# A change to a kernel

A Trainium2 kernel in Tile. Each change is traced through the code before it is run; then its result is given, and at the end why.

## The inputs

From the reference program:

~~~python
D_MODEL = 1024
BATCH = 1
SEQ = 1024
DEPTH = 1
A_HEADS = 8
A_HEAD_DIM = 64
A_QK = A_HEADS * 2 * A_HEAD_DIM
A_V = A_HEADS * 2 * A_HEAD_DIM
Q_BLOCK = 128
M_HEADS = 4
M_INNER = D_MODEL
M_HEAD_DIM = M_INNER // M_HEADS
CONV_WIDTH = 4
CHUNK = 64
NUM_BUCKETS = 32
MAX_DISTANCE = 128
D_FF = 4 * D_MODEL
N_IN = 2 * A_QK + A_V + 4 * M_INNER + 2 * M_HEADS + 2 * D_MODEL
EPS = 1e-6
kernel_name = "hybrid_diffattn_mlstm_gated_block"
_drawn_inputs = setup_inputs
def setup_inputs(seed: int = 0) -> dict:
    key = jax.random.key(seed)
    ks = jax.random.split(key, 24)
    nrm = lambda k, shape, sc: jax.random.normal(k, shape, jnp.float32) * sc
    gain = lambda k, shape: 1.0 + 0.02 * jax.random.normal(k, shape, jnp.float32)
    return {
        "x": nrm(ks[0], (BATCH, SEQ, D_MODEL), 1.0),
        "c": nrm(ks[1], (BATCH, D_MODEL), 1.0),
        "w_ada": nrm(ks[2], (DEPTH, D_MODEL, 6 * D_MODEL), 0.5 * D_MODEL ** -0.5),
        "b_ada": nrm(ks[3], (DEPTH, 6 * D_MODEL), 0.02),
        "norm_mix_g": gain(ks[4], (DEPTH, D_MODEL)),
        "norm_ffn_g": gain(ks[5], (DEPTH, D_MODEL)),
        "w_in": nrm(ks[6], (DEPTH, D_MODEL, N_IN), D_MODEL ** -0.5),
        "b_igate": nrm(ks[7], (DEPTH, M_HEADS), 0.1),
        "b_fgate": jnp.linspace(3.0, 6.0, M_HEADS, dtype=jnp.float32)[None, :] + nrm(ks[8], (DEPTH, M_HEADS), 0.1),
        "qn_g": gain(ks[9], (DEPTH, A_HEAD_DIM)),
        "kn_g": gain(ks[10], (DEPTH, A_HEAD_DIM)),
        "lam_qk": nrm(ks[11], (DEPTH, 4, A_HEAD_DIM), 0.1),
        "subln_g": gain(ks[12], (DEPTH, 2 * A_HEAD_DIM)),
        "rel_table": nrm(ks[13], (NUM_BUCKETS, A_HEADS), 0.5),
        "conv_w": nrm(ks[14], (DEPTH, CONV_WIDTH, 2 * M_INNER), CONV_WIDTH ** -0.5),
        "conv_b": nrm(ks[15], (DEPTH, 2 * M_INNER), 0.02),
        "mhn_g": gain(ks[16], (DEPTH, M_HEAD_DIM)),
        "w_a": nrm(ks[17], (DEPTH, A_V, D_MODEL), A_V ** -0.5),
        "w_m": nrm(ks[18], (DEPTH, M_INNER, D_MODEL), M_INNER ** -0.5),
        "w_out": nrm(ks[19], (DEPTH, D_MODEL, D_MODEL), D_MODEL ** -0.5),
        "w_ff1": nrm(ks[20], (DEPTH, D_MODEL, D_FF), D_MODEL ** -0.5),
        "w_ff2": nrm(ks[21], (DEPTH, D_FF, D_MODEL), D_FF ** -0.5),
    }
def setup_inputs(seed=0):
    import zlib
    import numpy as np
    out = dict(_drawn_inputs(seed))
    spreads = {}
    factors = {'norm_mix_g': 8.0,
     'norm_ffn_g': 6.206,
     'b_igate': 64.0,
     'qn_g': 8.0,
     'kn_g': 8.0,
     'lam_qk': 6.873,
     'subln_g': 32.024,
     'rel_table': 2.852,
     'conv_b': 64.0,
     'mhn_g': 34.288}
    for name, (base, spread) in spreads.items():
        noise = np.random.default_rng([zlib.crc32(name.encode()), seed]).standard_normal(out[name].shape)
        drawn = base * np.exp(spread * noise) if base else spread * noise
        out[name] = __import__('jax').numpy.asarray(drawn.astype(out[name].dtype))
    for name, factor in factors.items():
        out[name] = (out[name] * factor).astype(out[name].dtype)
    return out
~~~

## The kernel

This version passes the check below. Parts that the changes do not touch are left out, as marked.

~~~python
import math
from contextlib import ExitStack
import concourse.bass as bass
import concourse.tile as tile
from concourse import mybir
from concourse._compat import with_exitstack
F32 = mybir.dt.float32
F32R = mybir.dt.float32r
BF16 = mybir.dt.bfloat16
AF = mybir.ActivationFunctionType
ALU = mybir.AluOpType
AX = mybir.AxisListType
PSUM = bass.MemoryType.PSUM
DRAM = bass.MemoryType.DRAM
P = 128
S = 1024
D = 1024
NT = S // P
KT = D // P
AH = 8
MH = 4
# ... lines 22 to 37 left out
):
# ... lines 39 to 41 left out
    cp = ctx.enter_context(tc.tile_pool(name="cp", bufs=1))
    dp = ctx.enter_context(tc.tile_pool(name="dp", bufs=1, space=DRAM))
    wp = ctx.enter_context(tc.tile_pool(name="wp", bufs=2))
# ... lines 45 to 48 left out
    def wt(tag, shape, name, dt=F32):
        return sp.tile(shape, dt, name=name, tag=tag, bufs=BUFS[tag])
# ... lines 51 to 58 left out
    mv_d = dp.tile([S, D], F32, name="mv_d")
# ... lines 60 to 100 left out
    emn = cp.tile([P, NT, MH], F32, name="emn")
    wk = cp.tile([P, 3, 2, MH], F32, name="wk")
    at = cp.tile([P, 3, 2, MH], F32, name="at")
    dec = cp.tile([P, 2, MH], F32, name="dec")
    turn = [0]
    def split_lo(dst, src, hi, pool=None):
# ... lines 107 to 109 left out
        return (nc.gpsimd if pool else nc.vector).tensor_tensor(dst, src, hi.bitcast(F32), op=ALU.subtract)
    def load_w(parts, n, pool=None, factor=None):
        hi = wp.tile([P, 2048], F32R, name="w_hi", tag="wh")
        lo = wp.tile([P, 2048], F32R, name="w_lo", tag="wl")
        for q, (src, sel) in enumerate(parts):
            st = wp.tile([P, 1024], F32, name="w_st", tag="ws", bufs=2)
            m = src.shape[1]
            nc.sync.dma_start(st.rearrange("p (n c) -> p n c", n=m), src)
            sv = st.rearrange("p (n c) -> p n c", n=m)
# ... lines 119 to 133 left out
    class ActX:
        def __init__(self, name):
            self.t = [[xp.tile([P, 4, S], F32R, name=f"{name}{r}{i}", tag="x") for i in range(2)] for r in range(2)]
        def at(self, k, t0, n):
            return tuple(self.t[r][k // 4][:, k % 4, t0:t0 + n] for r in range(2))
    class ActY:
# ... lines 140 to 142 left out
        def at(self, k, t0, n):
            return self.h[k][:, t0:t0 + n], self.l[k][:, t0:t0 + n]
# ... lines 145 to 150 left out
    def next_w(more=True):
        ahead()
        w = plan.pop(0)[0]
        if more:
# ... lines 155 to 160 left out
    def proj_feat(a, w, o, c0, t0, n=512):
        for k in range(KT):
            bh, bl = a.at(k, t0, n)
            mm3(o, w[0][:, k, c0:c0 + P], w[1][:, k, c0:c0 + P], bh, bl, k == 0, k == KT - 1)
    def feat_steps(a, get_w, c0, t0, tag, out):
        box = []
        def step(q):
            if not q:
                box.append(bank(tag, "ps"))
            w = get_w()
            for k in range(q * KT // 2, (q + 1) * KT // 2):
                bh, bl = a.at(k, t0, 512)
                mm3(box[0], w[0][:, k, c0:c0 + P], w[1][:, k, c0:c0 + P], bh, bl, k == 0, k == KT - 1)
            if q == 2 - 1:
                out(box[0])
        return [lambda q=q: step(q) for q in range(2)]
    def tok_steps(a, get_w, j, tag, out):
        box = []
        def step(t, q):
            if not box:
                box.append(bank(tag, "ps"))
            w = get_w()
            for k in range(q * KT // 1, (q + 1) * KT // 1):
                ah, al = a.at(k, (j + t) * P, P)
                mm3(box[0][:, t * 256:(t + 1) * 256], ah, al, w[0][:, k, :], w[1][:, k, :], k == 0, k == KT - 1)
            if t and q == 1 - 1:
                out(box[0])
        return [lambda t=t, q=q: step(t, q) for t in range(2) for q in range(1)]
    def once(load):
        box = []
        def get():
            if not box:
                box.append(load())
            return box[0]
        return get
    def rsqrt(dst, src, n, scale):
        nc.vector.tensor_scalar(dst, src, scale, EPS, op0=ALU.mult, op1=ALU.add)
        nc.gpsimd.tensor_tensor(dst, dst, nhalf[:, 0:n], op=ALU.pow)
    def rsqrt_newton(dst, src, n, scale):
        nt = cp.tile([P, 2, 16], F32, name="nt", tag="nt", bufs=2)
        aa, tt = nt[:, 0, 0:n], nt[:, 1, 0:n]
        nc.vector.tensor_scalar(aa, src, scale, EPS, op0=ALU.mult, op1=ALU.add)
        nc.scalar.activation(dst, aa, AF.Ln)
        nc.scalar.activation(dst, dst, AF.Exp, scale=-0.5)
        nc.vector.tensor_tensor(tt, dst, dst, op=ALU.mult)
        nc.vector.scalar_tensor_tensor(tt, tt, -0.5, aa, op0=ALU.mult, op1=ALU.mult)
        nc.vector.scalar_tensor_tensor(dst, tt, 1.5, dst, op0=ALU.add, op1=ALU.mult)
    def run(steps):
        for f in steps:
            f()
    def weave(main, filler):
        done = 0
        for i, f in enumerate(main):
            f()
            want = (i + 1) * len(filler) // len(main)
            run(filler[done:want])
            done = want
    load = [0.0, 0.0]
    def busy(n):
        load[0] += n
    def passed(n):
        load[:] = [max(0.0, v - n) for v in load]
    def pick(pool=None, n=1):
        if pool is None:
            pool = load[1] + 3 * n < load[0] + n
        load[int(pool)] += 3 * n if pool else n
# ... lines 227 to 231 left out
    def parts(dst, src, pool=None, n=1):
        nc.scalar.activation(dst[0], src, AF.Copy)
        split_lo(dst[1], src, dst[0], pick(pool, n))
    def mm_block(ps, a, b, first):
        for k in range(4):
            (ah, al), (bh, bl) = a(k), b(k)
            for r, (p, q) in enumerate(((ah, bh), (ah, bl), (al, bh))):
# ... lines 239 to 243 left out
    def ws_tile():
        return wp.tile([P, 1024], F32, name="w_st", tag="ws", bufs=2)
    def w_tile():
        wturn[0] += 1
        return wp.tile([P, 2048], F32R, name="w_op", tag="wh" if wturn[0] % 2 else "wl")
    B = {}
    class Group:
# ... lines 251 to 264 left out
        def load_first(self):
            st = ws_tile().rearrange("p (k c) -> p k c", k=KT)
            nc.sync.dma_start(st, self.w[:, self.cs[0]:self.cs[0] + P].rearrange("(k p) c -> p k c", p=P))
            t = w_tile().rearrange("p (s r k c) -> p s r k c", s=2, r=2, k=4)
            for s in range(2):
                self.operand(1 + s, t[:, s], st[:, s * 4:s * 4 + 4, :])
# ... lines 271 to 274 left out
        def load(self):
            st, n, (c0, c1) = [], self.n, self.cs
            for q in range(2):
                w = self.w[q * 512:(q + 1) * 512]
                if n == P:
                    v = self.raw().rearrange("p (k c) -> p k c", k=4)
                    vs = [v[:, :, 0:P], v[:, :, P:2 * P]]
                    if c1 == c0 + P:
                        nc.sync.dma_start(v, w[:, c0:c0 + 256].rearrange("(k p) c -> p k c", p=P))
                        st.append(vs)
                        continue
                else:
                    vs = [self.raw().rearrange("p (k c) -> p k c", k=4) for _ in range(2)]
                for v, c in zip(vs, (c0, c1)):
                    nc.sync.dma_start(v, w[:, c:c + n].rearrange("(k p) c -> p k c", p=P))
                st.append(vs)
            self.st = st
        def weights(self, order):
            (a11, a21), (a12, a22) = self.st
            n, p = self.n // P, self.pool
            for q, i in enumerate(order):
                if n == 2:
                    t = w_tile().rearrange("p (r k c) -> p r k c", r=2, k=4)
                else:
                    if q % 2 == 0:
                        t2 = w_tile().rearrange("p (s r k c) -> p s r k c", s=2, r=2, k=4)
                    t = t2[:, q % 2]
                src = {1: a11, 2: a12, 4: a22, 5: a21, 6: a11, 3: a12, 7: None}[i]
                if i == 7:
                    src = self.s3()
                    sub(src, a11, a21, *p, n=n)
                elif i == 5:
                    add(a21, a21, a22, *p, n=n)
                elif i == 6:
                    sub(a11, a21, a11, *p, n=n)
                elif i == 3:
                    sub(a12, a12, a11, *p, n=n)
                self.operand(i, t, src)
        def s3(self):
            return wt("f", [P, 4, P], "s3")
        def p1(self):
# ... lines 316 to 320 left out
        def p2(self):
# ... lines 322 to 324 left out
        def p7(self):
# ... lines 326 to 330 left out
        def p5(self):
# ... lines 332 to 335 left out
        def p6(self):
# ... lines 337 to 341 left out
        def p3(self):
            for n in self.ns:
                self.prod(3, n, self.pb[n], False)
                self.out(0, 1, n, self.pb[n], self.m1[n], None)
        def p4(self):
# ... lines 347 to 356 stand in the diff
    nc.vector.tensor_scalar(th, th, 0.5, 0.5, op0=ALU.mult, op1=ALU.add)
    nc.vector.tensor_tensor(cond, ccol, th, op=ALU.mult)
    ssx = cp.tile([P, NT], F32, name="ssx")
    shg = cp.tile([P, 2, KT], F32, name="shg")
    gsc = cp.tile([P, KT], F32, name="gsc")
# ... lines 362 to 373 left out
    def x_turn(j):
        xt = xs.pop(j)
# ... lines 376 to 379 left out
    def x_out(j):
        for q, tp in enumerate(tps.pop(j)):
# ... lines 382 to 402 left out
    def modulate(q):
# ... lines 404 to 416 left out
        def step(n):
            m, k = n // 2, n % 2 * 2
            v = xT[q][m][:, k:k + 2, :]
            for i in range(2):
                kk = q * 4 + k + i
                vi, g, b = v[:, i, :], gsc[:, kk:kk + 1], shg[:, 0, kk:kk + 1]
                if q:
                    pin(nc.vector.tensor_scalar(vi, vi, g, b, op0=ALU.mult, op1=ALU.add))
                else:
                    pin(nc.scalar.activation(vi, vi, AF.Identity, bias=b, scale=g))
            hh, hl = (hT.t[r][q][:, k:k + 2, m * 256:(m + 1) * 256] for r in range(2))
            pin(nc.scalar.activation(hh, v, AF.Copy))
            run(rest[-1:])
            rest.append(lambda: pin(split_lo(hl, v, hh, n % 2 > 0)))
            if n == 7:
                run(rest[-1:])
        return [lambda n=n: step(n) for n in range(8)]
    gb = cp.tile([P, 8], F32, name="gb")
    def first_unit(wgs):
        w = next_w(False)
        ops = [bank("mm" if jj < 2 else "pa", "ops") for jj in range(4)]
        gps = [bank("pb", "gps") for _ in range(2)]
# ... lines 439 to 463 left out
    def out_gate(ps, h, g, into=None):
# ... lines 465 to 468 left out
        nc.sync.dma_start(tok_rows(mo_d, h * 256, g), mo.rearrange("p (t c) -> p t c", t=2))
    def tok_rows(d, c0, g):
        return d[g * 256:(g + 1) * 256, c0:c0 + 256].rearrange("(t p) c -> p t c", p=P)
# ... lines 472 to 474 left out
            nc.scalar.copy(gs[:, i * 512:(i + 1) * 512], gps[i][0:16, :])
        nc.sync.dma_start(gs_d, gs)
    def ml_gates():
# ... lines 478 to 483 stand in the diff
        tv = tp[:, 0:128].rearrange("p (t r) -> p t r", r=16)
        nc.vector.tensor_tensor(z, tv[:, :, 0:8], gb.unsqueeze(1).to_broadcast([P, NT, 8]), op=ALU.add)
        nc.vector.tensor_tensor(z, tv[:, :, 8:16], z, op=ALU.add)
        zf = z[:, :, 4:8]
        lcol = cp.tile([P, NT, MH], F32, name="lcol")
# ... lines 489 to 493 left out
        rep = wt("f", [P, NT, 2, 8, MH], "rep")
        for r, v in enumerate((lcol, cold)):
            nc.vector.tensor_copy(rep[:, :, r, :, :], v.unsqueeze(2).to_broadcast([P, NT, 8, MH]))
# ... lines 497 to 502 stand in the diff
                nc.tensor.transpose(
                    tp[0:64, t * P:(t + 1) * P], rep[:, q * 4 + t, :, :, :].rearrange("p r i h -> p (r i h)"), ident
                )
# ... lines 506 to 510 left out
        nc.sync.dma_start(k0, k_rows[0])
        nc.sync.dma_start(k1, k_rows[1])
        zf = wt("v", [32, S], "zf")
        nc.vector.tensor_tensor(zf, lf, k0, op=ALU.mult)
# ... lines 515 to 520 stand in the diff
        mcol = wt("f", [P, NT, MH], "mcol")
        nc.vector.tensor_copy(mcol, tp[:, 0:256].rearrange("p (t r) -> p t r", r=32)[:, :, 0:4])
        nc.vector.tensor_scalar(emn, mcol, -1.0, 88.0, op0=ALU.mult, op1=ALU.min)
# ... lines 524 to 526 left out
        for q, (m, v) in enumerate(((tri_le, lcol), (ones, lcol), (end_row, mcol))):
            nc.tensor.matmul(lps[:, q * 32:(q + 1) * 32], lhsT=m, rhs=flat(v), start=True, stop=True)
        ll = wt("f", [P, 3, NT, MH], "ll")
# ... lines 530 to 542 left out
        for v in (wk, at, dec):
            nc.scalar.activation(v, v, AF.Exp)
    def ada_unit(u):
# ... lines 546 to 557 stand in the diff
                    if kk == 0:
                        nc.vector.tensor_scalar(ac, stv[:, k, :], cond[:, 0:1], None, op0=ALU.mult)
                    else:
                        nc.vector.scalar_tensor_tensor(
                            ac, stv[:, k, :], cond[:, kk:kk + 1], ac, op0=ALU.mult, op1=ALU.add
                        )
        def total():
            ac = box[0]
            ps = bank("pa", "adp")
            if u < 4 or u >= 12:
                nc.tensor.matmul(ps[:, 0:256], lhsT=ones, rhs=ac, start=True, stop=True)
# ... lines 569 to 573 left out
            else:
                for t in range(2):
                    nc.tensor.matmul(
                        ps[:, 2 * t:2 * t + 2], lhsT=ac[:, t * P:(t + 1) * P], rhs=ones[:, 0:2], start=True, stop=True
# ... lines 578 to 583 left out
        return gather, total
    def gate_unit(i):
        dst = (sga_d, sgm_d)[i // 4]
        f = (i % 4) * 256
        get_w = once(next_w)
# ... lines 589 to 595 stand in the diff
        ), [])
    class Conv(Group):
        def __init__(self, i, h):
# ... lines 599 to 610 left out
        def conv(self, t):
            ch, u = self.ch + t, crow[t]
            scl = (0.5, 0.5 / 16.0)[self.i]
            ac = wt("b", [P, S], "cv")
            nc.scalar.activation(ac, u, AF.Identity, bias=cvb[:, ch:ch + 1], scale=cvw[:, 3, ch:ch + 1])
            for s in range(1, 4):
                nc.vector.scalar_tensor_tensor(
                    ac[:, s:S], u[:, 0:S - s], cvw[:, 3 - s, ch:ch + 1], ac[:, s:S], op0=ALU.mult, op1=ALU.add
                )
            nc.scalar.activation(u, ac, AF.Tanh, scale=0.5 / scl)
            nc.vector.scalar_tensor_tensor(ac, u, 1.0, ac, op0=ALU.add, op1=ALU.mult)
            busy(8)
            nc.sync.dma_start(mq_d[ch * P:(ch + 1) * P, :], ac)
    class Tok(Group):
        def __init__(self, *what):
# ... lines 626 to 632 stand in the diff
        def s3(self):
            return cr[0].rearrange("p (k c) -> p k c", k=4)
        def out(self, t, hf, n, a, b, into):
            (kind, h), g = self.what[t], hf * 2 + n
            c = into
            if b is not None:
                if c is None:
                    c = wt("f", [P, 512], "c")
                add(c, a, b, None if (t, hf) == (1, 1) else False)
            if kind == "o":
                if c is None:
                    c = wt("f", [P, 512], "c")
                    out_gate(a, h, g, c)
                else:
                    out_gate(c, h, g, c)
                return
            if c is None:
                c = wt("f", [P, 512], "c")
                nc.scalar.activation(c, a, AF.Copy)
            nc.sync.dma_start(tok_rows(mv_d if kind == "v" else av_d, h * 256, g), c.rearrange("p (t c) -> p t c", t=2))
    def ml_in(h, hd):
        def half(hf):
            if hf == 0:
                hd.update(qk={}, kc=[wt("b", [P, S], "kc") for _ in range(2)], v=[], o=[])
                for t in range(2):
                    nc.sync.dma_start(hd["kc"][t], mq_d[D + (h * 2 + t) * P:D + (h * 2 + t + 1) * P, :])
            ts_ = slice(hf * 512, hf * 512 + 512)
            q = wt("u", [P, 2, 512], "qr")
            nc.sync.dma_start(q, mq_d[h * 256:(h + 1) * 256, ts_].rearrange("(t p) s -> p t s", p=P))
            for i in (1, 0):
                for t in range(2):
# ... lines 664 to 671 stand in the diff
            nc.gpsimd.memset(vt[:, :, 1, 256:258].bitcast(F32), 0.0)
            hd["v"].append(vt)
            mo = wt("m", [P, 2, 256], "mo")
            nc.sync.dma_start(mo, tok_rows(mo_d, h * 256, g))
            hd["o"].append(mo)
# ... lines 677 to 683 stand in the diff
                bass.AP(
                    tensor=ea_d.tensor, offset=ea_d.offset + (g * 8 + h) * S + g * 256,
# ... lines 686 to 691 stand in the diff
                    blk, blk, pattern=[[1, P]], compare_op=ALU.is_ge, fill=NEG, base=0, channel_multiplier=-1
                )
# ... lines 694 to 699 stand in the diff
                ss = slice((g % 2 * 2 + b) * P, (g % 2 * 2 + b + 1) * P)
                for k in range(2):
                    q, kk = hd["qk"][0, k, g // 2], hd["qk"][1, k, g // 2]
                    mm3(st[:, b * 256:(b + 1) * 256], kk[:, 0, ss], kk[:, 1, ss], q[:, 0, tg], q[:, 1, tg], k == 0, k == 1)
            exf = ex.rearrange("p b t -> p (b t)")
            nc.vector.tensor_tensor(exf, st, exf, op=ALU.mult)
            sw = wt("e", [P, 2, 512], "sw", F32R)
            nc.scalar.activation(sw[:, 0, :], exf, AF.Copy)
            nc.vector.tensor_tensor(sw[:, 1, :], exf, sw[:, 0, :].bitcast(F32), op=ALU.subtract)
            state["sw", g] = sw
        def sums(g):
            nums = state["num", g] = [bank("pb", "num") for _ in range(2)]
            sw = state.pop(("sw", g))
            for b in range(2):
                v = hd["v"][g]
# ... lines 715 to 720 left out
        def keys(g):
            tp = bank("pb", "tp")
            for b in range(2):
                for t in range(2):
                    o = (b * 2 + t) * P
                    nc.tensor.transpose(tp[:, o:o + P], hd["kc"][t][:, (2 * g + b) * P:(2 * g + b + 1) * P], ident)
            kt = state["kt", g] = wt("e", [P, 2, 2, 256], "kt", F32R)
# ... lines 728 to 733 left out
        def carry(g):
            kt = state.pop(("kt", g))
            cps = [bank("pa", "cps") for _ in range(2)]
            for k in range(2):
                ks = slice(k * P, (k + 1) * P)
                for b in range(2):
                    mm3(
                        cps[k][:, 0:258], kt[:, 0, b, ks], kt[:, 1, b, ks], hd["v"][g][:, b, 0, :],
                        hd["v"][g][:, b, 1, :],
                        b == 0, b == 1,
                    )
            if g == 0:
                state["cm"] = wt("f", [P, 2, 258], "cm")
            cm = state["cm"]
# ... lines 748 to 754 left out
            ch = state["ch", g + 1] = wt("e", [P, 2, 2, 258], "ch", F32R)
            nc.scalar.activation(ch[:, 0], cm, AF.Copy)
            nc.vector.tensor_tensor(ch[:, 1], cm, ch[:, 0].bitcast(F32), op=ALU.subtract)
        def inter(g):
            ch = state.pop(("ch", g))
            it = state["it", g] = wt("f", [P, 2, 258], "it")
            for tt in range(2):
                ts_ = slice(g % 2 * 256 + tt * P, g % 2 * 256 + (tt + 1) * P)
                ps = bank("pa", "ips")
                for k in range(2):
                    q = hd["qk"][0, k, g // 2]
                    mm3(ps[:, 0:258], q[:, 0, ts_], q[:, 1, ts_], ch[:, 0, k, :], ch[:, 1, k, :], k == 0, k == 1)
                nc.scalar.activation(it[:, tt, :], ps[:, 0:258], AF.Copy, scale=at[:, g - 1, tt, h:h + 1])
# ... lines 768 to 774 stand in the diff
                num = nums[tt][:, 0:258]
                if g:
                    nc.vector.tensor_tensor(it[:, tt, :], num, it[:, tt, :], op=ALU.add)
                    num = it[:, tt, :]
                dn = cp.tile([P, 1], F32, name="dn", tag="dn", bufs=2)
# ... lines 780 to 783 left out
                nc.vector.tensor_scalar(hs[:, tt, :], num[:, 0:256], dn, None, op0=ALU.mult)
                nc.scalar.activation(nums[tt][:, 256:512], hs[:, tt, :], AF.Square, accum_out=ssh[:, tt:tt + 1])
            rsqrt(ssh, ssh, 2, 1.0 / 256)
            state["hs", g] = (hs, ssh)
        def finish(g):
            hs, ssh = state.pop(("hs", g))
            for tt in range(2):
                nc.vector.scalar_tensor_tensor(
                    hs[:, tt, :], hs[:, tt, :], ssh[:, tt:tt + 1], hd["o"][g][:, tt, :], op0=ALU.mult, op1=ALU.mult
                )
            tp = bank("pa", "tp")
            for k in range(2):
                for tt in range(2):
# ... lines 797 to 822 stand in the diff
        nc.vector.scalar_tensor_tensor(gsf, shf[:, 1, :], 1.0, gffn, op0=ALU.add, op1=ALU.mult)
        lamt = wt("f", [P, 256], "lamt")
        nc.sync.dma_start(lamt, bass.AP(tensor=lam_qk.tensor, offset=lam_qk.offset, ap=[[0, P], [1, 256]]))
        lv = lamt.rearrange("p (a b d) -> p a b d", a=2, b=2)
        nc.vector.tensor_tensor(lv[:, :, 0, :], lv[:, :, 0, :], lv[:, :, 1, :], op=ALU.mult)
        lsum = cp.tile([P, 2], F32, name="lsum")
        nc.vector.tensor_reduce(lsum, lv[:, :, 0, :], axis=AX.X, op=ALU.add)
# ... lines 830 to 833 left out
        relt = cp.tile([32, AH], F32, name="relt")
# ... lines 835 to 846 left out
    def at_qk(h, hd):
        get_w = once(next_w)
        hd["raw"] = {}
        def out(ps, hf, jj):
            if jj == 0:
                hd["raw"][hf] = wt("u", [P, 4, 256], "raw")
            nc.scalar.copy(hd["raw"][hf][:, jj * 2:jj * 2 + 2, :], ps.rearrange("p (t c) -> p t c", t=2))
        return sum((
# ... lines 855 to 857 left out
    def at_v(h, vts):
        w = []
        def read(g):
            vr = wt("f", [P, 2, 256], "vr")
            nc.sync.dma_start(vr, tok_rows(av_d, h * P, g))
            vt = wt("v", [P, 4, 2, P], "va", F32R)
            parts((vt[:, :, 0, :], vt[:, :, 1, :]), vr.rearrange("p t (a d) -> p (t a) d", a=2))
            vts.append(vt)
        if h // 2 in (0,):
            return [lambda g=g: read(g) for g in range(4)]
        def step(jj):
            if not w:
                w.append(next_w())
            ps = bank("mm", "vps")
            for t in range(2):
                proj_tok(hT, w[0], ps[:, t * 256:(t + 1) * 256], jj * 2 + t)
            vt = wt("v", [P, 4, 2, P], "va", F32R)
            psv = ps.rearrange("p (a d) -> p a d", a=4)
            nc.scalar.activation(vt[:, :, 0, :], psv, AF.Copy)
            nc.vector.tensor_tensor(vt[:, :, 1, :], psv, vt[:, :, 0, :].bitcast(F32), op=ALU.subtract)
            vts.append(vt)
        return [lambda jj=jj: step(jj) for jj in range(4)]
    def at_prep(h, hd):
        hd["q"] = {}
        def norm(hf):
            if hf == 0:
                hd["k"] = [wt("r", [P, S], "kb", F32R) for _ in range(2)]
                bs = hd["bs"] = wt("b", [P, S], "bs")
# ... lines 886 to 888 left out
            raw = hd["raw"][hf]
            sq = wt("e", [P, 4, 256], "sq")
            nc.scalar.activation(sq, raw, AF.Square)
            rr = cp.tile([P, 16], F32, name="rr", tag="rr", bufs=2)
            nc.vector.tensor_reduce(rr, sq.rearrange("p t (g d) -> p (t g) d", d=64), axis=AX.X, op=ALU.add)
# ... lines 894 to 896 left out
        def turn_(hf, i):
            if i == 0:
                hd["q"][hf] = [wt("r", [P, 2, 512], "qe", F32R) for _ in range(2)]
            qe, kb = hd["q"][hf], hd["k"]
            ts_ = slice(hf * 512, hf * 512 + 512)
            tp = bank("pb", "tp")
            for t in range(4):
                nc.tensor.transpose(tp[:, t * P:(t + 1) * P], hd["raw"][hf][:, t, i * P:(i + 1) * P], ident)
# ... lines 905 to 917 left out
        return [
            lambda: norm(0), lambda: norm(1), lambda: turn_(0, 0), lambda: turn_(0, 1), lambda: turn_(1, 0),
            lambda: turn_(1, 1),
        ]
    def at_core(h, hd, vts):
        state = {}
        def soft(qi):
            hf, q4 = qi // 4, qi % 4
            n = (qi + 1) * P
            mneg = cp.tile([P, 4], F32, name="mneg", tag="mneg", bufs=3)
            ssum = cp.tile([P, 4], F32, name="ssum", tag="ssum", bufs=3)
            es = []
            for e in range(2):
                ee = wt("e", [P, S], "ee")
                step = 512 if n % 512 in (0, 256, 384) or n < 512 else n // 2
                for c0 in range(0, n, step):
                    w = min(step, n - c0)
                    lg = bank("pa", "lg")
                    for r in range(2):
                        nc.tensor.matmul(
                            lg[:, 0:max(256, w)], lhsT=hd["q"][hf][e][:, r, q4 * P:(q4 + 1) * P],
                            rhs=hd["k"][e][:, c0:c0 + max(256, w)], start=r == 0, stop=r == 1,
# ... lines 940 to 942 left out
                    nc.vector.tensor_tensor_reduce(
                        ee[:, c0:c0 + w], lg[:, 0:w], hd["bs"][:, n - c0 - w:n - c0][:, ::-1], -0.125, first,
# ... lines 945 to 949 left out
                es.append(ee)
# ... lines 951 to 957 left out
            state[qi] = (es[0], ssum)
        def turn_p(qi):
            pe = state[qi][0]
            state["pt", qi] = []
            for g in range((qi + 4) // 4):
# ... lines 963 to 973 left out
                state["pt", qi].append((pth, ptl))
        def sums(qi):
            hf, q4 = qi // 4, qi % 4
            if q4 == 0:
                state["y", hf] = (wt("m", [P, 4, P], "yt"), cp.tile([P, 4], F32, name="ssy", tag="ssy", bufs=2))
            yt, ssy = state["y", hf]
            _, ssum = state.pop(qi)
            pts = state.pop(("pt", qi))
# ... lines 982 to 997 left out
        def finish(hf):
            yt, _ = state.pop(("y", hf))
# ... lines 1000 to 1002 left out
            yo = wt("m", [P, 512], "ya")
            nc.scalar.activation(yo, tp, AF.Copy, scale=subg)
            nc.gpsimd.dma_start(ya_d[h * P:(h + 1) * P, hf * 512:(hf + 1) * 512], yo)
        steps = []
        for n in range(8 + 1):
            if n < 8:
                steps.append(lambda qi=n: soft(qi))
            if 0 <= n - 1 < 8:
                steps.append(lambda qi=n - 1: turn_p(qi))
            if n >= 1:
                steps.append(lambda qi=n - 1: sums(qi))
            if n == 5:
                steps.append(lambda: finish(0))
        return steps, [lambda: finish(1)]
    def reload(a, src, pool=None):
        def step(t0, k):
            st = wp.tile([P, 2, 512], F32, name="w_st", tag="ws", bufs=2)
            nc.sync.dma_start(st, src[k * P:(k + 2) * P, t0:t0 + 512].rearrange("(k p) t -> p k t", p=P))
            for i in range(2):
                ah, al = a.at(k + i, t0, 512)
                nc.scalar.activation(ah, st[:, i, :], AF.Copy)
                split_lo(al, st[:, i, :], ah, pool)
        return [lambda t0=t0, k=k: step(t0, k) for t0 in (0, 512) for k in range(0, KT, 2)]
    def gated(src, f0, t0):
        sg = wt("f", [P, 512], "sg")
        nc.sync.dma_start(sg, src[f0:f0 + P, t0:t0 + 512])
        nc.scalar.activation(sg, sg, AF.Tanh, scale=0.5)
        def out(ps):
            nc.vector.scalar_tensor_tensor(sg, sg, 1.0, ps, op0=ALU.add, op1=ALU.mult)
            return sg
        return out
    def m_unit(ym, u):
        get_w = once(next_w)
        def part(t, t0):
            f0 = u * 256 + t * P
            box = []
            steps = feat_steps(
                ym, get_w, t * P, t0, "mm",
                lambda ps: nc.gpsimd.dma_start(mb_d[f0:f0 + P, t0:t0 + 512], box[0](ps)),
            )
            def start():
                box.append(gated(sgm_d, f0, t0))
                steps[0]()
            return [start] + steps[1:]
        return sum((part(t, t0) for t0 in (0, 512) for t in range(2)), [])
    def cols(c0, pool=None):
        plan.append(lambda: load_cols(w_in[0], c0, pool))
    def gate_cols(i):
        cols((C_GA, C_GM)[i // 4] + (i % 4) * 256, True)
    def qk_cols(h):
        srcs = [
# ... lines 1054 to 1063 stand in the diff
            cols(C_AV + h * P, True)
        if h + 1 < AH:
            qk_cols(h + 1)
        if h in AT_GATES:
            gate_cols(AT_GATES[h])
    for u in range(4):
        plan.append(lambda u=u: load_cols(w_m[0], u * 256, True))
    ada = [ada_unit(u) for u in range(16)]
    for j in range(NT + 3):
# ... lines 1073 to 1082 left out
        if j == 2:
# ... lines 1084 to 1096 left out
            for i, g in enumerate((b_igate, b_fgate)):
# ... lines 1098 to 1101 left out
    weave(modulate(0), [lambda j=j: load_mod(1, j) for j in range(NT)])
# ... lines 1103 to 1106 left out
    run(later)
# ... lines 1108 to 1117 left out
    def right(i, tags):
# ... lines 1119 to 1121 left out
        for m in range(2):
            if i == 7:
                srcs.append(wt("b", [P, 4, 256], "t3"))
# ... lines 1125 to 1139 left out
    half(1)
    gate_rows(gps)
    right(6, "rrrr")
# ... lines 1143 to 1155 stand in the diff
            nc.sync.dma_start(qg[hf * 64:(hf + 1) * 64, i:i + 1], g.rearrange("o d -> d o"))
# ... lines 1157 to 1179 stand in the diff
            first, vals = nxt
    vts = []
    run(at_v(0, vts) + late + at_prep(0, heads[0]))
    late = []
    for h in range(AH):
        core, nlate = at_core(h, heads[h], vts)
        filler = list(late)
        if h + 1 < AH:
            filler += at_qk(h + 1, heads[h + 1])
            if h in AT_GATES:
                filler += gate_unit(AT_GATES[h])
            filler += at_prep(h + 1, heads[h + 1])
        else:
            ym = ActX("ym")
            units = sum((m_unit(ym, u) for u in range(4)), [])
            filler += reload(ym, ym_d, True) + units[0:12 * 2]
        weave(core, filler)
        late = nlate
        if h % 2 and h + 1 < AH:
            vts = []
            run(at_v(h + 1, vts))
    class Chunks:
        def __init__(self, xs):
# ... lines 1203 to 1207 left out
            self.t = [self.t_set() for _ in range(2)]
            self.sets = 0
        def t_set(self):
            ts = [
                wp.tile([P, 2048], F32R, name="t_op", tag=t).rearrange("p (k r c) -> p k r c", k=2, r=2)
# ... lines 1213 to 1217 left out
        def prep(self):
# ... lines 1219 to 1222 left out
            i, order, left, right, _ = self.jobs[n]
# ... lines 1224 to 1269 left out
        def run(self):
            i, order, _, _, out = self.jobs[self.n]
            s, t = self.s[self.n % 2], self.t[self.n % 2]
            self.n += 1
            if i in (1, 5, 6, 7):
                tags = ("pb", "pb", "pb", "pa") if self.sets % 2 else ("mm", "mm", "pa", "pa")
                self.sets += 1
                bs = [bank(b, "cps") for b in tags]
                if i != 6:
                    setattr(self, {1: "p2", 5: "p3", 7: "p4"}[i], bs)
            else:
                bs = getattr(self, f"p{i}")
            for j in range(4):
                mm_block(bs[j], lambda k: tuple(v[:, j * P:(j + 1) * P] for v in s(k)), t, i in (1, 5, 6, 7))
                out(i, j, bs[j])
                passed(4.3)
# ... lines 1286 to 1291 left out
    def fetch(tag, name, src, ks, then=None):
        ts = []
        for k in ks:
# ... lines 1295 to 1298 left out
            ts.append(t)
        return ts
    run(late)
    raw_l = [wt("r", [P, D], "wa") for _ in range(8)]
    raw_r = [wt("v" if k // 4 else "e", [P, S], "yar") for k in range(8)]
    for k in range(8):
        nc.sync.dma_start(raw_l[k], w_a[0][k * P:(k + 1) * P, :])
        nc.sync.dma_start(raw_r[k], ya_d[k * P:(k + 1) * P, :])
    rest = units[12 * 2:]
# ... lines 1308 to 1313 stand in the diff
    nc.vector.tensor_scalar(gta, gta, 0.5, None, op0=ALU.mult)
    def behind(t):
        nc.vector.tensor_tensor(t, t, gta, op=ALU.mult)
        busy(2)
    def merge(dst, c, f0, t0):
        mb = wt("m", [P, 512], "mb")
        nc.sync.dma_start(mb, mb_d[f0:f0 + P, t0:t0 + 512])
        sg = gated(sga_d, f0, t0)(c)
        busy(1)
        add(dst, sg, mb)
# ... lines 1324 to 1347 left out
    run(rest[4:])
    for n in range(7):
# ... lines 1350 to 1352 left out
        ch.run()
        if n == 5:
            wo += fetch("v", "wo", w_out[0], range(4, 8), behind)
            xr = fetch("r", "xr", x2, range(8))
            ssq = cp.tile([P, NT, 2], F32, name="ssq")
            ssf = cp.tile([P, NT], F32, name="ssf")
# ... lines 1359 to 1361 left out
            def rms(j):
# ... lines 1363 to 1365 left out
                nc.vector.tensor_reduce(ssf[:, js], ssq[:, js, :], axis=AX.X, op=ALU.add)
# ... lines 1367 to 1404 left out
    def norm_feat(js, act, dst):
        def feat(k):
            tp = bank("pb", "tp")
            for t, j in enumerate(js):
                nc.tensor.transpose(tp[:, t * P:(t + 1) * P], xr[j][:, k * P:(k + 1) * P], ident)
            g, b = gsf[:, k:k + 1], shf[:, 0, k:k + 1]
            if k in act:
                nc.scalar.activation(dst(k), tp, AF.Identity, bias=b, scale=g)
            else:
                nc.vector.tensor_scalar(dst(k), tp, g, b, op0=ALU.mult, op1=ALU.add)
                busy(1.2)
        return [lambda k=k: feat(k) for k in range(KT)]
    class Ff1(Group):
        def __init__(self, g):
            super().__init__(
                w_ff1[0], (g * 256, g * 256 + P), P,
                lambda: wt("u", [P, 1024], "w_st") if g % 2 else ws_tile(), "b" if g < 4 else "m",
# ... lines 1422 to 1438 left out
    def b_tile(i, tag, n):
# ... lines 1440 to 1442 left out
        else:
            ts = [wt(tag, [P, 2, 512], f"b{n}", F32R) for _ in range(4)]
# ... lines 1445 to 1451 left out
    for n in range(7):
        ch.prep()
        ch.run()
        if n == 5:
            b_tile(1, "x", "11")
            b_tile(2, "x", "21")
            run([lambda k=k: half0(k) for k in range(8)])
    run([lambda k=k: half0(k) for k in range(8, 8)])
    g0.load_first()
    g1.load_first()
    rw = [wt("r", [P, 2, 512], "rw") for _ in range(4)]
# ... lines 1463 to 1485 left out
    def left(g, order, load=False):
        if load:
            g.load()
        g.weights(order)
    todo = dict(
        a=g0.p1, b=g1.p1, c=g2.load_first, d=g0.p2, e=g3.load_first, f=g1.p2, g=g2.p1, h=g2.p2, i=g3.p1, j=g3.p2,
        k=lambda: left(g0, (7, 5), True), l=lambda: left(g1, (7, 5), True), m=g0.p7, n=g1.p7,
# ... lines 1493 to 1498 left out
    run([todo[x] for x in "abc0d1ef23kgltihpqjmrsn"])
# ... lines 1500 to 1504 left out
    g0.p5()
    g1.p5()
    for g in (g0, g1):
        g.weights((6, 3))
# ... lines 1509 to 1511 left out
    run([g0.p6, g1.p6, g0.p3, g1.p3])
    for g in (g0, g1):
        g.weights((4,))
    run([g0.p4, g1.p4])
    for g in groups[2:]:
        g.load()
        if g in (g2, g3):
            g.weights((7, 5, 6, 3, 4))
            run([g.p7, g.p5, g.p6, g.p3, g.p4])
        elif g is not groups[-1]:
            g.weights((1, 7, 2, 5, 6, 3, 4))
            run([g.p1, g.p7, g.p2, g.p5, g.p6, g.p3, g.p4])
        else:
            g.weights((1, 7, 2, 5, 6, 3, 4))
            run([g.p1, g.p7, g.p2, g.p5, g.p6, g.p3, g.p4])
    NC = DFF // 1024
    acc = [xp.tile([P, 2, 4, 512], F32, name=f"acc{n}", tag="x") for n in range(3)]
    au, aa, av, ab, ac = (acc[n // 2][:, n % 2] for n in range(5))
    for q, t0, c0 in ((aa, 0, 0), (ab, 0, 512), (ac, 512, 0), (av, 512, 512)):
        nc.sync.dma_start(q, xn_d[t0:t0 + 512, c0:c0 + 512].rearrange("(t p) c -> p t c", p=P))
    gtf = wp.tile([P, D], F32, name="gtf", tag="ws", bufs=2)
    nc.sync.dma_start(gtf, gt_d[1])
    def out_f(c, i, j, ps):
        d = {1: au, 7: av, 2: aa, 4: ac, 5: av, 6: au, 3: ab}[i]
# ... lines 1536 to 1540 left out
        if last:
            for q in {4: (ac,), 5: (av, ab)}.get(i, ()):
                add(q[:, j], q[:, j], au[:, j])
            if i == 6:
                for q in (ac, av, ab):
                    add(q[:, j], ps, q[:, j], False)
            for q, t0, c0 in {2: ((aa, 0, 0),), 6: ((ac, 4, 0), (av, 4, 512)), 3: ((ab, 0, 512),)}.get(i, ()):
                nc.sync.dma_start(out2[(t0 + j) * P:(t0 + j + 1) * P, c0:c0 + 512], q[:, j])
    ch = Chunks(xp.tile([P, 4, 2, 512], F32R, name="s_op", tag="x"))
    def fetch_ff2(c):
        wf, at_ = [], []
        for k in range(8):
# ... lines 1553 to 1557 left out
            wf.append(w)
# ... lines 1559 to 1589 left out
def kernel(**inputs):
# ... lines 1591 to 1598 left out
    for name, a in {**given, **_constants()}.items():
        arrays[f"in_{name}_dram"] = a
        args.append(nc.dram_tensor(f"in_{name}_dram", a.shape, _mybir.dt.from_np(a.dtype), kind="ExternalInput").ap())
    for i, (shape, dtype) in enumerate(_OUTS):
        dt = _mybir.dt.from_np(_np.dtype(dtype))
        args.append(nc.dram_tensor(f"out_{i}_dram", shape, dt, kind="ExternalOutput").ap())
# ... lines 1605 to 1609 left out
~~~

## The check

Each version is built for the chip and then run in the instruction-level simulator with its race detector on. The run must end, and the outputs must be finite and agree with the reference within bounds. A version can fail by a data race, a semaphore race, a deadlock, NaN or inf, wrong values, a read of memory that it has not written, or a refusal by the build. The simulator fills memory that was never written with NaN and refuses most reads of bytes that still belong to an earlier tile. Tile gives a tile its slot at its first write; tiles of one tag take their slots in the order in which the code first writes them, while other ready work may be reordered; a deadlock over slots is found when the kernel is built.

## Change 1, to the kernel above

~~~diff
--- before.py
+++ after.py
@@ -347,10 +347,10 @@
             for n in self.ns:
                 self.prod(4, n, self.pc[n], False)
                 self.out(1, 0, n, self.pc[n], self.m1[n], self.m1[n])
-        def all(self):
+        def all(self, filler=()):
             self.load()
             self.weights((1, 7, 2, 5, 6, 3, 4))
-            run([self.p1, self.p7, self.p2, self.p5, self.p6, self.p3, self.p4])
+            weave([self.p1, self.p7, self.p2, self.p5, self.p6, self.p3, self.p4], filler)
     hT = ActX("hT")
     th = cp.tile([P, KT], F32, name="th")
     nc.scalar.activation(th, ccol, AF.Tanh, scale=0.5)
@@ -478,6 +478,7 @@
         z = wt("f", [P, NT, 8], "z")
         gs = wt("b", [16, S], "gs")
         nc.sync.dma_start(gs, gs_d)
+        yield
         tp = bank("pa", "tp")
         for t in range(NT):
             nc.tensor.transpose(tp[:, t * 16:(t + 1) * 16], gs[:, t * P:(t + 1) * P], ident[0:16, 0:16])
@@ -497,6 +498,7 @@
         lf = wt("v", [32, S], "lf")
         zi = wt("v", [32, S], "zi")
         mt = wt("v", [32, S], "mt")
+        yield
         for q in range(2):
             tp = bank("pb", "tp")
             for t in range(4):
@@ -515,6 +517,7 @@
         nc.vector.tensor_tensor_scan(zf, k1, zf, 0.0, op0=ALU.mult, op1=ALU.add)
         nc.vector.tensor_tensor(zf, zf, mt, op=ALU.subtract)
         nc.sync.dma_start(ea_d, zf)
+        yield
         tp = bank("pb", "tp")
         for t in range(NT):
             nc.tensor.transpose(tp[:, t * 32:(t + 1) * 32], mt[:, t * P:(t + 1) * P], ident[0:32, 0:32])
@@ -546,12 +549,11 @@
         c0 = 2048 + u * 256
         box = []
         def gather():
-            ac = cp.tile([P, 256], F32, name="ac", tag="ac", bufs=1)
+            ac = wt("f", [P, 256], "ac")
             box.append(ac)
             src = w_ada[0][:, c0:c0 + 256].rearrange("(k p) c -> p k c", p=P)
             for q in range(2):
-                st = wp.tile([P, 1024], F32, name="w_st", tag="ws", bufs=2)
-                stv = st.rearrange("p (k c) -> p k c", k=4)
+                stv = cr[1].rearrange("p (k c) -> p k c", k=4)
                 nc.sync.dma_start(stv, src[:, q * 4:q * 4 + 4, :])
                 for k in range(4):
                     kk = q * 4 + k
@@ -589,7 +591,7 @@
         def out(ps, t, t0):
             sg = wt("f", [P, 512], "sg")
             nc.scalar.copy(sg, ps)
-            nc.gpsimd.dma_start(dst[f + t * P:f + (t + 1) * P, t0:t0 + 512], sg)
+            nc.sync.dma_start(dst[f + t * P:f + (t + 1) * P, t0:t0 + 512], sg)
         return sum((
             feat_steps(hT, get_w, t * P, t0, "mm", lambda ps, t=t, t0=t0: out(ps, t, t0))
             for t in range(2) for t0 in (0, 512)
@@ -626,7 +628,7 @@
             cols = {"v": C_MV, "o": C_MO, "a": C_AV}
             self.what, self.n_raw = what, 0
             super().__init__(w_in[0], [cols[w] + h * 256 for w, h in what], 2 * P, self.raw_tile)
-        pool = (None, True,)[1:]
+        pool = (None,)[1:]
         def raw_tile(self):
             self.n_raw += 1
             return ws_tile() if self.n_raw < 3 else wt("b", [P, 1024], "w_st")
@@ -664,8 +666,12 @@
                     d = hd["qk"][i, t, hf] = wt("r", [P, 2, 512], "qk", F32R)
                     parts((d[:, 0, :], d[:, 1, :]), hd["kc"][t][:, ts_] if i else q[:, t, :])
         def vals(g):
-            vr = wt("f", [P, 2, 256], "vr")
-            nc.sync.dma_start(vr, tok_rows(mv_d, h * 256, g))
+            if g % 2 == 0:
+                hd["vr"] = wt("u", [P, 2, 2, 256], "vr")
+                nc.sync.dma_start(
+                    hd["vr"], mv_d[g * 256:(g + 2) * 256, h * 256:(h + 1) * 256].rearrange("(g t p) c -> p g t c", p=P, t=2)
+                )
+            vr = hd["vr"][:, g % 2]
             vt = wt("v", [P, 2, 2, 258], "vt", F32R)
             parts((vt[:, :, 0, 0:256], vt[:, :, 1, 0:256]), vr)
             nc.gpsimd.memset(vt[:, :, 0, 256:258].bitcast(F32), 1.0)
@@ -677,7 +683,7 @@
         return half, vals
     def ml_core(h, hd, more):
         state = {}
-        def weights(g):
+        def pre(g):
             ex = wt("f", [P, 2, 256], "ex")
             nc.sync.dma_start(
                 ex,
@@ -686,6 +692,7 @@
                     ap=[[0, P], [4 * S, 2], [1, 256]],
                 ),
             )
+            state["ex", g] = ex
             for b in range(2):
                 blk = ex[:, b, b * P:(b + 1) * P]
                 nc.gpsimd.affine_select(
@@ -694,6 +701,8 @@
                 nc.scalar.activation(blk, blk, AF.Exp, bias=cold[:, 2 * g + b, h:h + 1])
             nc.scalar.activation(ex[:, 0, P:256], ex[:, 0, P:256], AF.Exp, bias=colo[:, 2 * g, h:h + 1])
             nc.gpsimd.memset(ex[:, 1, 0:P], 0.0)
+        def weights(g):
+            ex = state.pop(("ex", g))
             st = bank("pa", "st")
             tg = slice(g % 2 * 256, g % 2 * 256 + 256)
             for b in range(2):
@@ -768,7 +777,7 @@
         def norm(g):
             nums = state.pop(("num", g))
             it = state.pop(("it", g)) if g else None
-            hs = wt("f", [P, 2, 256], "hs")
+            hs = it[:, :, 0:256] if g else wt("f", [P, 2, 256], "hs")
             ssh = cp.tile([P, 2], F32, name="ssh", tag="ssh", bufs=2)
             for tt in range(2):
                 j = 2 * g + tt
@@ -797,26 +806,23 @@
                     nc.tensor.transpose(
                         tp[:, k * 256 + tt * P:k * 256 + (tt + 1) * P], hs[:, tt, k * P:(k + 1) * P], ident
                     )
-            yo = wt("f", [P, 2, 256], "yo")
+            yo = hs
             for k in range(2):
                 nc.scalar.activation(yo[:, k, :], tp[:, k * 256:(k + 1) * 256], AF.Copy, scale=mhg[:, k:k + 1])
-            nc.gpsimd.dma_start(
+            nc.sync.dma_start(
                 ym_d[h * 256:(h + 1) * 256, g * 256:(g + 1) * 256].rearrange("(k p) t -> p k t", p=P), yo
             )
         def step(f, g):
             return lambda: f(g)
-        steps = [step(keys, 0), step(weights, 0), step(carry, 0), step(sums, 0)]
-        for g in range(1, 4):
-            steps.append(step(weights, g))
-            if g < 3:
-                steps.append(step(keys, g))
-            steps += [step(norm, g - 1), step(inter, g)]
-            if g < 3:
-                steps.append(step(carry, g))
-            steps += [step(sums, g), step(finish, g - 1)]
-            if g == 2 and more:
-                steps += [lambda: more[0](0), lambda: more[1](0), lambda: more[1](1)]
-        steps.append(step(norm, 3))
+        fs = dict(P=pre, K=keys, W=weights, C=carry, S=sums, N=norm, I=inter, F=finish)
+        steps = []
+        for w in "P0 K0 W0 P1 C0 W1 K1 S0 P2 N0 I1 C1 W2 S1 K2 F0 P3 N1 I2 C2 W3 X0 S2 X1 F1 N2 I3 X2 S3 F2 N3".split():
+            if w[0] == "X":
+                if more:
+                    i = int(w[1])
+                    steps.append((lambda: more[0](0), lambda: more[1](0), lambda: more[1](1))[i])
+            else:
+                steps.append(step(fs[w[0]], int(w[1])))
         return steps, [step(finish, 3)]
     def at_start():
         tc.keep_in_program_order(nc.scalar.preload_act_table_set("natural_log_exp_and_others"))
@@ -1054,10 +1060,10 @@
             w_in[0][:, c0 + h * P:c0 + (h + 1) * P].rearrange("(k p) c -> p k c", p=P) for c0 in (C_AQ, C_AK)
         ]
         plan.append(lambda: load_w([(srcs[q], lambda v, q=q: v[:, :, q * P:(q + 1) * P]) for q in range(2)], KT, True))
-    AT_GATES = {0: 4, 2: 5, 4: 6, 6: 7}
+    AT_GATES = {2: 5, 4: 6, 6: 7}
     cols(C_MO)
-    for h in range(MH):
-        gate_cols(h)
+    for i in range(MH + 1):
+        gate_cols(i)
     qk_cols(0)
     for h in range(AH):
         if h % 2 == 0 and h // 2 not in (0,):
@@ -1143,13 +1149,20 @@
     right(4, "rruu")
     cr = [wt("r", [P, S], "crow") for _ in range(2)]
     crow = cr
+    toks = ((("v", 0), ("v", 1)), (("v", 2), ("v", 3)), (("o", 1), ("o", 2)), (("o", 3), ("a", 0)))
+    extra = [[] for _ in range(7 * len(toks))]
+    na = 0
+    while na < 16 and na * 2 + 6 < len(extra):
+        extra[na * 2].append(ada[na][0])
+        extra[na * 2 + 6].append(ada[na][1])
+        na += 1
+    extra = [lambda v=v: run(v) for v in extra]
+    for q, what in enumerate(toks):
+        Tok(*what).all(extra[q * 7:q * 7 + 7])
     for h in range(MH):
         for i in range(2):
             Conv(i, h).all()
-    for what in ((("v", 0), ("v", 1)), (("v", 2), ("v", 3)), (("o", 1), ("o", 2)), (("o", 3), ("a", 0))):
-        Tok(*what).all()
     ahead()
-    ml_gates()
     qg = cp.tile([P, 2], F32, name="qg")
     for i, g in enumerate((qn_g, kn_g)):
         for hf in range(2):
@@ -1157,23 +1170,31 @@
     late = []
     heads = [dict() for _ in range(AH)]
     mls = [dict() for _ in range(MH)]
+    mg = ml_gates()
+    units = sum((gate_unit(i) for i in range(1)), [])
+    for i in range(len(units)):
+        if i in (0, 3, 6):
+            next(mg, None)
+        units[i]()
+    for _ in mg:
+        pass
     first, vals = ml_in(0, mls[0])
     first(0)
     vals(0)
     vals(1)
     for h in range(MH):
-        a = ada[4 * h:4 * h + 4]
         first(1)
         vals(2)
         vals(3)
         nxt = ml_in(h + 1, mls[h + 1]) if h < MH - 1 else None
         core, nlate = ml_core(h, mls[h], nxt)
-        filler = late + gate_unit(h)
+        filler = late + gate_unit(h + 1)
+        if na + h < 16:
+            n = len(filler)
+            filler.insert(n // 3, ada[na + h][0])
+            filler.insert(n * 2 // 3, ada[na + h][1])
         if h == MH - 1:
             filler += [at_start] + at_qk(0, heads[0])
-        for u in range(4):
-            filler.insert((2 * u + 1) * len(filler) // 8, a[u][0])
-            filler.insert((2 * u + 2) * len(filler) // 8, a[u][1])
         weave(core, filler)
         late = nlate
         if nxt:
@@ -1308,6 +1329,7 @@
     run(rest[0:4])
     mgs = [xp.tile([P, 2, 4, 512], F32, name=f"mg{n}", tag="x") for n in range(3)]
     (m11, m21), (m12, m22), (u1, u2) = ((t[:, 0], t[:, 1]) for t in mgs)
+    load[:] = [0.0, 0.0]
     ch = Chunks(xp.tile([P, 4, 2, 512], F32R, name="s_op", tag="x"))
     gta = wp.tile([P, D], F32, name="gta", tag="ws", bufs=2)
     nc.sync.dma_start(gta, gt_d[0])
~~~

### Trace

1. Hunks in order.
 - `Group.all` takes a `filler` and weaves it over seven products.
 - `ml_gates` becomes a generator with three `yield`s.
 - `ada_unit.gather`: `ac` moves from a one-slot `cp` tag to tag "f"; staging moves from tag "ws" to `cr[1]`.
 - `gate_unit` stores on the sync queue.
 - `Tok.pool` becomes `()`.
 - `vals`: one "u" tile per two groups instead of an "f" tile each.
 - `ml_core`: `weights` splits into `pre` and `weights`; `hs` aliases `it`; `yo` aliases `hs`; steps come from a string; the `ym_d` store moves to sync.
 - `AT_GATES` loses head 0; `gate_cols` runs for five units.
 - Tok before Conv, with ada units as `extra`; gate unit 0 woven with `ml_gates`; one ada unit per head.
 - `load` is reset before `ch`.

2. Plan order. Pops are `cols(C_MO)`, then gate columns 0..4, then `qk_cols(0)`. Consumers: `gate_unit(0)` before the heads, then `gate_unit(h + 1)` for h = 0..3, giving 1..4; then `at_qk(0)`. Attention uses 5, 6, 7 at heads 2, 4, 6, matching `AT_GATES`. This closes.

3. Generator. `gate_unit(0)` gives 4 × 2 = 8 steps. `next(mg, None)` at 0, 3, 6 stops at the three yields and `for _ in mg` executes the rest. `lf`, `zi`, `mt` are generator locals, so names survive. `cold`, `emn`, `wk`, `at` are finished before `first(0)`. Closed.

4. New aliases. For g > 0, `hs = it[:, :, 0:256]`, and `num` is `it[:, tt, :]`. The multiply by `dn` writes each element over itself, with `dn` in another tile. Column 256 lies outside `hs`. In `finish`, the transposes read all of `hs` before `yo = hs` is overwritten from `tp`; Tile tracks that write-after-read. Both are [P, 2, 256], so the values hold. The `ym_d` store sees `yo` with the same shape.

5. Core order. P0 precedes W0, P3 precedes W3; C0 makes `ch` 1 before I1; S2 precedes N2; N3 is last and `finish(3)` returns late. X0 needs `hd` of the next head, and X1 and X2 call its `vals` 0 and 1; `vals(2)` opens a new pair by `g % 2 == 0`. The `mv_d` view covers rows g*256 to (g+2)*256 as (g t p), matching `tok_rows`. Nothing missing here.

6. Which ada units run? `toks` has 4 entries, so `extra` has 28 slots. The loop needs `na * 2 + 6 < 28`. Trip na = 0 uses slots 0 and 6; na = 5 uses 10 and 16; na = 10 uses 20 and 26; na = 11 asks 28 < 28 and stops. Units 0..10 run there, with `na` = 11. The heads add `ada[na + h]`: 11, 12, 13, 14. The guard `na + h < 16` never bites. Unit 15 is never called, while the removed code used `ada[4 * h:4 * h + 4]`, all 16.

7. What is lost? `c0 = 2048 + 15 * 256 = 5888`, the last 256 of 6144 ada columns, in the branch `u >= 12`, which covers the last gate's 1024 columns. `nc.sync.dma_start(gtf, gt_d[1])` later reads a full gate row. The store lines inside `total` are left out, but no printed call replaces unit 15. Those gate columns stay unwritten, which would mean NaN at run time. This needs the build to finish.

8. Does the `cr[1]` staging survive the build? `cr = [wt("r", [P, S], "crow") for _ in range(2)]`. Units 0..10 use it during Tok, before Conv's use of `crow[t]`; Tok's `s3` uses `cr[0]`, so there is no overlap. Reuse of one buffer by successive gathers is ordered by tracked dependencies.

9. But units 11..14 also write `cr[1]`, woven into heads 0..3. The slot is freed only after every accessor, so `cr[1]` holds an "r" slot until unit 14 in head 3. Before the change its last use was Conv, ahead of the heads.

10. "r" demand in a head: `hd["qk"][i, t, hf] = wt("r", ...)` makes 4 tiles per half, 8 per head. X0 allocates the next head's first 4 after W0, W1, I1 have finished with half 0. So 8 slots carried this before, and 9 are needed now. `BUFS` is left out. Other uses also fit exactly 8: `raw_l` and `xr` are 8 each; "rrrr" and "rruu" are `right` tiles, with 2 of `cr`.

11. Could the count exceed 8? A rough space view in KiB, against 208 usable per the Trainium skill's SBUF page: `hT` alone needs four "x" tiles of 16, so 64; "wh", "wl" at two of 8 and "ws" at two of 4 make 40. About 104 remains. Eight "r" take 32; "v" and "e" need roughly four each of about 4, so 33; "b", "u", "f", "m" and the constants claim most or all of the rest. A spare "r" slot is unlikely, though not excluded.

12. With 8 slots, follow head 0. `first(0)` takes 4, `first(1)` takes 3 more; the eighth, `qk[0, 1, 1]`, waits for `cr[1]`. Unit 11 in head 0's filler can run, as its `ac` comes near a third of the way. Then W2 reads `hd["qk"][0, 1, 1]` and stalls, as does I2. I2's `it` is an "f" tile, first written by the activation that needs that query.

13. Unit 12's `ac = wt("f", [P, 256], "ac")` belongs to head 1, after head 0's `it` in the "f" order. Tiles of one tag are first written in code order, so unit 12 cannot pass it. The cycle: `qk` tile 8 waits for `cr[1]`'s release; that waits for units 12..14; their `ac` waits behind `it` for g = 2; that waits for `qk` tile 8. Reordering cannot break it.

14. Remaining items. `ac` in "f" is written once and accumulated. The sync stores are plain f32 copies, legal there. `Tok.pool = ()` leaves `sub` and `add` to choose their engine. The `load` reset affects only engine choice.

15. Weighing. Two faults stand. The missing unit 15 follows wholly from printed lines and would show NaN or an unwritten read in the last output columns. The slot cycle depends on "r" having 8 slots, which the printed peaks and the space strongly suggest, and it is met when the kernel is built, before any value is computed. The forecast is a slot deadlock at build, with the unwritten gate columns as the next failure.

Verdict before the run: it deadlocks (chance of passing: 3 in 100).

### Result

The version produced NaN or inf.

~~~text
NonfiniteError: gt_d_83 has 32768 nan elements, 25%
~~~

## Trying a fix

Steps 6 and 7 found it. Unit 15's 256 columns over 128 partitions make the 32768 NaN elements, 25% of the 128 by 1024 row `gt_d[1]`, likely what `gt_d_83` counts. One more unit must fit before the heads; unit 11 still has slot 22 to gather.

~~~diff
--- before.py
+++ after.py
@@ -1153,7 +1153,7 @@
     extra = [[] for _ in range(7 * len(toks))]
     na = 0
-    while na < 16 and na * 2 + 6 < len(extra):
+    while na < 16 - MH:
         extra[na * 2].append(ada[na][0])
-        extra[na * 2 + 6].append(ada[na][1])
+        extra[min(na * 2 + 6, len(extra) - 1)].append(ada[na][1])
         na += 1
     extra = [lambda v=v: run(v) for v in extra]
~~~

Units 0 to 11 now run with the Tok groups and 12 to 15 with the heads, so all 16 column blocks are written. Unit 11 gathers in slot 22 and totals in slot 27, the last; at most three `ac` tiles stay open, as before, and its use of `cr[1]` still precedes Conv. The new risk is the slot order: heads 0 to 2 now run the `u >= 12` branch, whose lines are partly left out. A later hidden fault remains possible. Chance of passing: 88 in 100.

The patched version passed the check.

The run confirms that placing every unit removes the NaN; the patched version was not run on a chip. It cures the fault: unit 11 moves from head 0 into the last Tok group, with five slots from gather to total where the other units there have six, and head 0 runs unit 12 instead. The store into `gt_d` stands in left-out lines, so the link from unit 15 to that row rests on the count and on the pass. "One more unit must fit before the heads" is too strong: a head could take two. "heads 0 to 2 now run" the `u >= 12` branch is new for head 0 only; heads 1 to 3 already ran it.

## Why change 1 failed

The rule comes from the check: the simulator fills memory that was never written with NaN. Before the change, `ada[4 * h:4 * h + 4]` over four heads ran all 16 units, whatever the fillers' lengths. A chip would be harmed too, by the code: nothing computes those gate columns, so the output would use whatever DRAM held (not run).

The trace in hindsight. Steps 6 and 7 found the fault and counted it correctly. Steps 10 to 13 and the ranking in 15 went wrong. The forecast deadlock assumed exactly 8 slots of "r", yet `BUFS` is left out; step 11 filled the gap with guesses ("roughly four each") and "unlikely". Eight `raw_l` tiles or eight `xr` tiles show a use of 8, not a limit of 8.

The failing version built and ran, so the predicted cycle did not exist. The patched version keeps `stv = cr[1].rearrange(...)`, `ac` in tag "f" and units 12 to 15 inside the heads, and it passes. Step 12 is also false even with 8 slots. No printed line reads the half-0 tiles of `hd["qk"]` after W1 and I1, because `g // 2` is 0 only for groups 0 and 1. Their four slots therefore come free before W2, and `qk[0, 1, 1]` can take one without waiting for `cr[1]`; so the 9 slots of step 10 are not needed either. The actual slot count is not shown.

What the print did show was that no printed line calls unit 15 on any schedule. Step 15 should have put that certain omission above a cycle resting on an unprinted count.

To carry over. When a change redistributes a fixed list of work over new loops, list every index that each loop runs and compare with the full list. Rank an omission proved that way above a slot deadlock that needs an unprinted buffer count.
